# A change to a kernel

A Trainium2 kernel in raw Bass. Each change is traced through the code before it is run; then its result is given, and at the end why.

## The inputs

From the reference program:

~~~python
D_MODEL = 1024
BATCH = 1
SEQ = 256
DEPTH = 2
HEAD_DIM = 64
NA_HEADS = 8
DIFF_HEADS = 4
GQA_Q_HEADS = 8
GQA_KV_HEADS = 2
BRANCH_WIDTH = 512
N_BRANCHES = 3
D_FF = 2816
GRID_W = 64
NA_WIN_ROWS = 8
NA_WIN_COLS = 16
WINDOW = 128
BLOCK = 128
T5_BUCKETS = 32
T5_MAX_DIST = 128
T5_HEADS = DIFF_HEADS + GQA_Q_HEADS
NEG_INF = -1e30
EPS = 1e-6
PROJ_SPLITS = (
    NA_HEADS * HEAD_DIM, NA_HEADS * HEAD_DIM, NA_HEADS * HEAD_DIM,
    DIFF_HEADS * 2 * HEAD_DIM, DIFF_HEADS * 2 * HEAD_DIM, DIFF_HEADS * 2 * HEAD_DIM,
    GQA_Q_HEADS * HEAD_DIM, GQA_KV_HEADS * HEAD_DIM, GQA_KV_HEADS * HEAD_DIM,
)
W_IN_COLS = sum(PROJ_SPLITS)
PROJ_OFFSETS = tuple(sum(PROJ_SPLITS[:i + 1]) for i in range(len(PROJ_SPLITS) - 1))
CHUNK = 64
N_MEM = 256
N_A_LAYERS = DEPTH // 2
N_B_LAYERS = DEPTH - N_A_LAYERS
MAIN_WIDTH = 3 * D_MODEL // 4
MEM_WIDTH = D_MODEL // 4
MIX_WIDTH = MAIN_WIDTH + MEM_WIDTH
HG_HEAD_DIM = 128
HG_HEADS = MAIN_WIDTH // HG_HEAD_DIM
MEM_HEADS = 4
def setup_inputs(seed=0):
    out = dict(first_inputs(seed))
    for name, value in second_inputs(seed + 1).items():
        if name != "x":
            out[name + "_2"] = value
    return out
def setup_inputs(seed=0):
    import zlib
    import numpy as np
    out = dict(_drawn_inputs(seed))
    spreads = {}
    factors = {'b_gate': 8.0,
     'na_rpb': 3.627,
     'diff_subln_g': 3.693,
     'gqa_sink': 8.0,
     'ffn1_norm_2': 4.724,
     'mix_norm_2': 3.891,
     'mem_norm_2': 8.0,
     'mem_q_gain_2': 8.0,
     'mem_k_gain_2': 8.0,
     'hgrn_o_gain_2': 5.566,
     'fox_q_gain_2': 25.037,
     'kv_norm_2': 8.0,
     'fox_f_bias_2': 5.952,
     'fox_k_gain_2': 21.96,
     'ffn2_norm_2': 5.561}
    for name, (base, spread) in spreads.items():
        noise = np.random.default_rng([zlib.crc32(name.encode()), seed]).standard_normal(out[name].shape)
        drawn = base * np.exp(spread * noise) if base else spread * noise
        out[name] = __import__('jax').numpy.asarray(drawn.astype(out[name].dtype))
    for name, factor in factors.items():
        out[name] = (out[name] * factor).astype(out[name].dtype)
    return out
~~~

## The kernel

This version passes the check below. Parts that the changes do not touch are left out, as marked.

~~~python
import math
from contextlib import ExitStack
import numpy as np
import concourse.bass as bass
from concourse import mybir
F32 = mybir.dt.float32
F32R = mybir.dt.float32r
ALU = mybir.AluOpType
ACT = mybir.ActivationFunctionType
AX_X = mybir.AxisListType.X
P = 128
D_MODEL = 1024
SEQ = 256
DEPTH = 2
D_FF = 2816
KT = D_MODEL // P
FT = D_FF // P
TT = SEQ // P
HD = 64
# ... lines 20 to 22 left out
GRID_W = 64
RING = 4
SLOT = 16 * P
# ... lines 26 to 30 left out
R_BG, R_LB, R_HG, R_SUB, R_MQ, R_MK, R_FQ, R_FK, R_FB, R_BOTH, R_EPS = 0, 48, 54, 55, 57, 59, 61, 62, 63, 64, 72
# ... lines 32 to 50 left out
    first = np.clip(col - 8, 0, GRID_W - 16)
# ... lines 52 to 76 left out
        self.fill = [0] * 8
        self.o = 0
        self.link = 0
# ... lines 80 to 91 left out
def mixed_transformer(nc, A, C, out):
# ... lines 93 to 131 left out
    HEADS = 6
# ... lines 133 to 137 left out
        before = [("sums", j - 1, 0)] if j else []
# ... lines 139 to 168 left out
    with ExitStack() as ctx:
        def sb(name, shape, dt=F32):
            return ctx.enter_context(nc.sbuf_tensor(name, shape, dt))
        def sem(name):
            return ctx.enter_context(nc.semaphore(name))
        ring_base = (nc.sbuf_base + 31) // 32 * 32
        sb("weights", [P, RING * SLOT + 8])
        raw = nc.alloc_sbuf_tensor_at("raw", [P, RING, SLOT], F32, offset=ring_base)
        wlo = nc.alloc_sbuf_tensor_at("wlo", [P, RING, SLOT], F32R, offset=ring_base)
        whi = sb("whi", [P, RING, SLOT], F32R)
        xT = sb("xT", [P, KT, SEQ])
# ... lines 180 to 182 left out
        tick = sb("tick", [P, 2])
        accT = sb("accT", [P, 2, 2, SEQ])
# ... lines 185 to 188 left out
        memk = sb("memk", [P, DEPTH, 2, SEQ])
# ... lines 190 to 213 left out
        K = 1024
# ... lines 215 to 255 left out
        hS = at("hS", 54 * K + 256, [P, TT, P])
        hdiag = at("hdiag", 75 * K + 512, [P, TT, HD])
        hcross = at("hcross", 55 * K + 256, [P, P])
# ... lines 259 to 276 left out
        ps = ctx.enter_context(nc.psum_tensor("ps", [P, 8, 512], F32))
# ... lines 278 to 283 stand in the diff
        acc_copied = sem("acc_copied")
        summed = sem("summed")
        acc_free = sem("acc_free")
        z_post = sem("z_post")
        gate_done = sem("gate_done")
        x_ready = sem("x_ready")
# ... lines 290 to 296 left out
        filled = [sem(f"filled{i}") for i in range(8)]
        drained = [sem(f"drained{i}") for i in range(8)]
# ... lines 299 to 302 left out
        hx_ready, hs_ready = sem("hx_ready"), sem("hs_ready")
        ho_sq, ho_lo, ho_rs, ho_n = sem("ho_sq"), sem("ho_lo"), sem("ho_rs"), sem("ho_n")
        hl_hi, seg_ready = sem("hl_hi"), sem("seg_ready")
        hs_half, hn_rs, hn_mul, hg_mul = sem("hs_half"), sem("hn_rs"), sem("hn_mul"), sem("hg_mul")
# ... lines 307 to 316 left out
        mk_sq, mk_rs = sem("mk_sq"), sem("mk_rs")
        small_exp = sem("small_exp")
        nat_turned, t5_done = sem("nat_turned"), sem("t5_done")
        lb_ready, fz_ready, fz_log, fl_ready = sem("lb_ready"), sem("fz_ready"), sem("fz_log"), sem("fl_ready")
        gate_out, gate_in = sem("gate_out"), sem("gate_in")
        blk_ready, o_low, o_high, out_sem = sem("blk_ready"), sem("o_low"), sem("o_high"), sem("out_sem")
        dve_link = sem("dve_link")
        block = ctx.enter_context(nc.Block())
        vecs = [(0, R_NORM, 0, A["norm_g"].rearrange("l j (k p) -> (l j k) p", p=P)),
# ... lines 326 to 367 left out
        def _(sp):
            n = Place()
            def load(g, r, src):
# ... lines 371 to 377 stand in the diff
                if kind not in SLOTS:
                    continue
                if kind == "ffn":
# ... lines 381 to 384 left out
                    ring_loop(sp, FT // 2, pair)
# ... lines 386 to 388 left out
                else:
                    for s in range(SLOTS[kind]):
                        load(n.g + s, (n.g + s) % RING, slot_sources(kind, arg[0] if arg else 0, s))
                        if kind == "start" and s == 2:
                            sp.dma_start(natl[:, 1], A["x"][0].rearrange("(t p) d -> p t d", p=P)).then_inc(nat_in[1], 16)
                            sp.dma_start(cst[:, C_BLK:C_SEG], C[:, C_BLK:C_SEG]).then_inc(cst_in, 16)
                        if kind == "start" and s == 3:
                            sp.dma_start(hot[:, :], C[:, C_HOT:C_END]).then_inc(hot_in, 16)
                n.g += SLOTS[kind]
            sp.wait_ge(blk_ready, 1)
            for k in range(4):
                for q in range(4):
                    dst = bass.AP(out.tensor, k * P + 32 * q, [[D_MODEL, 32], [32 * D_MODEL, SEQ // 32], [1, 32]])
                    sp.dma_start(dst, oblk[32 * q:32 * q + 32, k, :].rearrange("p (c j) -> p c j", j=32)).then_inc(out_sem, 16)
            rows_of = out[0].rearrange("(t p) d -> p t d", p=P)
            for pair in range(2):
                part_ = slice(SEQ * pair, SEQ * pair + SEQ)
                for t, done in ((1, o_high), (0, o_low)):
                    sp.wait_ge(done, pair + 1)
                    sp.dma_start(rows_of[:, t, 512 + SEQ * pair:512 + SEQ * pair + SEQ], onat[:, t, part_]).then_inc(out_sem, 16)
            sp.wait_ge(out_sem, 16 * (16 + 2 * TT))
        @block.gpsimd
        def _(pool):
# ... lines 412 to 436 left out
            for kind, *arg in PLAN:
                if kind == "mix":
                    l = arg[0]
                    for u, (what, j, _) in enumerate(MIX_UNITS):
                        for c in range(1 if what == "diff" else 2):
# ... lines 442 to 457 left out
                            else:
                                head = j - 4 if what == "diff" else 4 + 2 * (j - 8) + c
# ... lines 460 to 477 left out
        def _(pe):
# ... lines 479 to 612 left out
            for kind, *arg in PLAN:
                if kind == "start":
# ... lines 615 to 660 left out
                    def later_vectors():
                        pe.wait_ge(x_ready, 4)
# ... lines 663 to 679 left out
                elif kind == "ffn":
# ... lines 681 to 695 left out
                        for m in range(2):
                            slot(n.g + 2 + 2 * i + m, n.g + 2 + 2 * j + m, n.e + 2 + 2 * i + m, n.e + m, h)
# ... lines 698 to 711 stand in the diff
                        return ps[:, 2 * ((n.e + nt // 2) % 2) + nt % 2 if nt < 4 else nt, :]
                    for s in range(FT // 2):
                        weights(n.g + s)
                        r = (n.g + s) % RING
                        if s == 0:
                            for m in range(2):
                                pe.wait_ge(summed, n.e - 1 + m)
                                for k in range(4):
# ... lines 720 to 722 left out
                                    last = product([down(nt) for nt in nts], r, [k * 512 + nt * P for nt in nts], act[:, k, :],
                                                   k == 0, False)
                        elif s == 5:
                            pe.wait_ge(act_lo, FT // 2 * (n.f + 1))
                            for nt in range(0, KT, 2):
# ... lines 728 to 736 stand in the diff
                                                   nt >= 4 and kk == 0, nt < 4 and kk == 1)
                                if nt < 4:
                                    last.then_inc(down_done, 1)
# ... lines 740 to 746 stand in the diff
                                                   act[:, 16 + kk, :], False, kk == 3)
                                if nt == 0:
                                    last.then_inc(down_done, 1)
                        else:
                            for kk in range(4):
                                k = 4 * (s % 6) + kk if s < 5 else 4 * (s - 6) + kk
                                if s < 5 and k % 2 == 0:
# ... lines 754 to 762 stand in the diff
                                    gate_totals()
                        last.then_inc(slot_done, 1)
# ... lines 765 to 767 left out
                elif kind == "mix":
                    e0 = n.e
                    turned_fill = {}
                    def logits(b):
                        pe.wait_ge(acc_free, e0 + {"na": 4, "diff": 10, "gqa": 15}[BATCHES[b][0][0]])
                        for i in range(2):
                            u = 2 * b + i
                            keys = kdup[:, (u - 8) // 2, :] if u >= 8 else qk[:, u, 1, :]
                            for c in range(2):
                                rows_ = slice(HD * c, HD * c + HD)
# ... lines 778 to 1151 left out
        def _(act_e):
# ... lines 1153 to 1160 left out
            def split(g, gr):
                if isinstance(g, int) and g >= TOTAL:
                    return
                act_e.wait_ge(raw_in[gr % RING], 4 * g + (16 - 4 * (gr % RING)))
                if not isinstance(g, int) or g >= RING:
                    act_e.wait_ge(slot_done, g - (RING - 1))
                fn(whi[:, gr % RING, :], raw[:, gr % RING, :], ACT.Copy).then_inc(hi_done, 1)
# ... lines 1168 to 1204 left out
            def token_out(g, bank, dst, scales):
# ... lines 1206 to 1208 left out
                last.then_inc(acc_copied, 1)
            def rsqrt(dst, srcs, width, drains, done):
                load_roots()
                for b, (d, src) in zip(drains, srcs):
                    act_e.wait_ge(filled[b], n.fill[b])
                    fn(d, src, ACT.Ln, bias=epsc[:, 0:1], scale=1.0 / width).then_inc(drained[b], 1)
# ... lines 1215 to 1230 left out
            def rows_out(dst, src, b=6, scale=1.0):
                n.use(b)
                act_e.wait_ge(filled[b], n.fill[b])
                fn(dst, src, ACT.Copy, scale=scale).then_inc(drained[b], 1)
# ... lines 1235 to 1240 left out
            for kind, *arg in PLAN:
                if kind == "start":
# ... lines 1243 to 1247 left out
                    def mem_pair(l, j):
# ... lines 1249 to 1251 left out
                        for i in range(2):
                            k = 2 * j + i
# ... lines 1254 to 1274 stand in the diff
                    copy_out(0, 0, 0, 0)
                    token_sums(0, range(1, 2))
                    token_sums(1)
                    load_roots()
                    fn(ssq[:, :], ssq[:, :], ACT.Ln, bias=epsc[:, 0:1], scale=1.0 / D_MODEL).then_inc(ssq_done, 1)
# ... lines 1280 to 1284 left out
                    guard[0] = (acc_free, 1)
# ... lines 1286 to 1289 left out
                    guard[0] = (acc_free, 3)
# ... lines 1291 to 1298 left out
                    act_e.wait_ge(acc_free, 3)
                    fn(qm[:, 1], memk[:, 1], ACT.Square).then_inc(mk_sq, 1)
# ... lines 1301 to 1308 left out
                elif kind == "norm":
                    act_e.wait_ge(slot_done, n.g)
# ... lines 1311 to 1513 left out
                elif kind == "hgrn":
                    def head(what, hh, t):
                        if what == "turn":
                            n.use(2)
                            act_e.wait_ge(filled[2], n.fill[2])
                            fn(hlh[:, hh % 2].rearrange("p a n -> p (a n)"), ps[:, 2, 0:SEQ], ACT.Copy).then_inc(hl_hi, 1)
                        elif what == "decay":
                            if table[0] == "sigmoid":
                                load_roots()
                            for b in range(2):
                                n.use(4 + b)
                                act_e.wait_ge(filled[4 + b], n.fill[4 + b])
                                if t == b == 0:
                                    act_e.wait_ge(lf_done, hh // 2 + 1)
                                    fn(hX[:, hh % 2, 0, :], hlf[:, hh // 2 % 2, hh % 2, :], ACT.Exp)
                                l0 = 4 if t else 1
                                fn(hX[:, hh % 2, l0:4 * t + 4, b * P:(b + 1) * P],
                                   ps[:, 4 + b, 0:(4 * t + 4 - l0) * P].rearrange("p (a n) -> p a n", n=P),
                                   ACT.Exp).then_inc(drained[4 + b], 1)
# ... lines 1533 to 1540 stand in the diff
                            act_e.wait_ge(filled[b], n.fill[b])
                            root = hroot if hh // 2 == 1 else sq[:, 6:8, :]
                            if hh == 4:
                                act_e.wait_ge(hn_mul, 1)
                            fn(sq[:, hh, :], ps[:, b, P:3 * P], ACT.Copy)
                            fn(root[:, hh % 2, :], ps[:, b, P:3 * P], ACT.Square).then_inc(drained[b], 1)
                        else:
                            root = hroot if hh == 1 else sq[:, 6:8, :]
                            flat = root[:, :, :].rearrange("p a n -> p (a n)")
                            b = norm_bank(hh)
                            n.use(b)
                            rsqrt(flat, [(flat, ps[:, b, :])], P, [b], hn_rs)
                    def mem(what, u):
# ... lines 1554 to 1566 left out
                        elif what == "values":
                            act_e.wait_ge(filled[MEM_VALUES], n.use(MEM_VALUES))
                            fn(yh[:, 6:8, 0:SEQ], ps[:, MEM_VALUES, :].rearrange("p (a n) -> p a n", a=2), ACT.Copy).then_inc(y_hi, 1)
                    def turn_at(s, p):
                        for what, z in hgrn_order(s)[p]:
                            if what != "head":
# ... lines 1573 to 1579 stand in the diff
                    for s in range(13):
                        if s < 2:
                            split(n.g + s + 2, n.g + s + 2)
                        if s == 0:
# ... lines 1584 to 1589 stand in the diff
                        def logs():
                            act_e.wait_ge(f_gate, hp + 1)
                            fn(hlf[:, hp % 2], hlf[:, hp % 2], ACT.Ln).then_inc(lf_done, 1)
# ... lines 1593 to 1600 stand in the diff
                            fn(dst, t, ACT.Sigmoid if part == 0 else ACT.Tanh).then_inc(z_post, 1)
                            table[0] = "sigmoid" if part == 0 else "tanh"
# ... lines 1603 to 1741 left out
        def _(dve):
            n = Place()
            v = nc.vector
            def link(ins):
                n.link += 1
                ins.then_inc(dve_link, 1)
                dve.wait_ge(dve_link, n.link)
            def split(g, gr):
                if isinstance(g, int) and g >= TOTAL:
                    return
                dve.wait_ge(hi_done, g + 1)
                v.tensor_tensor(wlo[:, gr % RING, :], raw[:, gr % RING, :], whi[:, gr % RING, :].bitcast(F32), ALU.subtract)\
                    .then_inc(lo_done, 1)
            def acc(er):
                return ps[:, 2 * (er % 2):2 * (er % 2) + 2, 0:SEQ]
            def add_up(dst, c, e, er, cr=None, scaled=True, root=None):
                dve.wait_ge(acc_copied, c + 1)
                v.tensor_tensor(dst, acc(er), accT[:, (c if cr is None else cr) % 2], ALU.add).then_inc(summed, 1)
                dve.wait_ge(summed, e + 1)
                if not scaled:
                    return
                if root is None:
                    dve.wait_ge(rstd_ready, n.n)
                v.tensor_tensor(dst, dst, rstd2 if root is None else root, ALU.mult).then_inc(acc_free, 1)
            def token_taken(c, e):
                dve.wait_ge(acc_copied, c + 1)
                dve.wait_ge(summed, e)
                v.memset(tick[:, 0:1], 0.0).then_inc(summed, 1)
                dve.wait_ge(acc_free, e)
                v.memset(tick[:, 1:2], 0.0).then_inc(acc_free, 1)
# ... lines 1772 to 1778 left out
            def sum_squares(j, weighted=False):
                n.squares += 1
                dve.wait_ge(sq_ready, n.squares)
                if weighted:
                    for i in range(2):
                        k = 2 * j + i
                        if j == 0:
                            ins = v.tensor_scalar(sqw[:, i, :], sq[:, k, :], gain(1, R_BOTH + k), None, ALU.mult)
                        else:
                            ins = v.scalar_tensor_tensor(sqw[:, i, :], sq[:, k, :], gain(1, R_BOTH + k), sqw[:, i, :], ALU.mult, ALU.add)
# ... lines 1789 to 1804 left out
            def small_vectors():
# ... lines 1806 to 1831 left out
                for l in range(DEPTH):
                    lam_init = 0.8 - 0.6 * math.exp(-0.3 * l)
                    link(v.tensor_tensor(lamw[:, l, 4:5], lamw[:, l, 3:4], lamw[:, l, 2:3], ALU.subtract))
                    link(v.tensor_scalar(lamw[:, l, 4:5], lamw[:, l, 4:5], -lam_init, None, ALU.add))
            for kind, *arg in PLAN:
                if kind == "start":
# ... lines 1838 to 1845 left out
                    def take(j):
                        dve.wait_ge(nat_turned, 4 + j + 1)
                        v.tensor_copy(xT[:, 2 * j:2 * j + 2, :].rearrange("p a n -> p (a n)"), ps[:, 4 + j, :]).then_inc(x_ready, 1)
                    dve.wait_ge(gm_turned, 1)
                    v.tensor_copy(gmem[:, :], ps[:, 3, 0:16]).then_inc(gm_in, 1)
# ... lines 1851 to 1860 stand in the diff
                        mem_pair(0, j)
                    quarter(0, 0)
                    mem_pair(0, 3)
                    for q in range(1, 4):
                        quarter(0, q)
                    for q in range(4):
                        quarter(1, q)
# ... lines 1868 to 1870 left out
                    dve.wait_ge(acc_copied, 1)
                    v.tensor_tensor(memk[:, 0], acc(0), accT[:, 0], ALU.add).then_inc(summed, 1)
# ... lines 1873 to 1877 left out
                    for i in range(4):
# ... lines 1879 to 1884 stand in the diff
                    v.tensor_copy(rstd[:, 0:SEQ], ps[:, 3, SEQ:]).then_inc(rstd_ready, 1)
                    n.n = 1
                    dve.wait_ge(rstd_ready, 1)
                    rstdm2 = bass.AP(rstdm[:, :].tensor, rstdm[:, :].offset, [rstdm[:, :].ap[0], [0, 2], [1, SEQ]])
# ... lines 1889 to 1902 stand in the diff
                    n.use(5)
                    dve.wait_ge(filled[5], 1)
                    v.scalar_tensor_tensor(t5s[0:12, :], ps[0:12, 5, :], 1.0 / SCALE, hot[0:12, 512:1024],
                                           ALU.mult, ALU.add).then_inc(t5_done, 1)
# ... lines 1907 to 1909 left out
                    token_taken(3, 3)
# ... lines 1911 to 1923 left out
                elif kind == "ffn":
# ... lines 1925 to 1928 left out
                    def pair(i, j):
                        g, gr = n.g + 2 * i, n.g + 2 * j
                        add_up(b1, n.c + 2 * i + 1, n.e + 2 * i + 1, n.e + 1, n.c + 1)
                        dve.wait_ge(acc_free, n.e + 2 * i + 2)
# ... lines 1933 to 1947 left out
                    if arg[0] == 6:
                        dve.wait_ge(fz_log, 3)
                        v.tensor_tensor_scan(fz[:, 0, :], fz[:, 2, :], fz[:, 1, :], 0.0, ALU.add, ALU.subtract).then_inc(fl_ready, 1)
# ... lines 1951 to 1954 left out
                    def gate_rows(heads):
                        for hh in heads:
                            ins = v.scalar_tensor_tensor(fb[:, 0, hh, :], fb[:, 1, hh, :], fdn[:, 1, hh:hh + 1], caus[:, 0, :],
# ... lines 1958 to 1966 left out
                    for s in range(FT // 2):
# ... lines 1968 to 1986 left out
                        if arg[0] == 4 and 1 <= s <= 4:
                            dve.wait_ge(final_rstd, 1)
                            for k in (2 * s - 2, 2 * s - 1):
                                ins = v.scalar_tensor_tensor(xT[:, k, :], xT[:, k, :], gain(0, R_FINAL + k), rstdf[:, :],
                                                             ALU.mult, ALU.mult)
                            ins.then_inc(x_ready, 1)
                            n.x += 1
# ... lines 1994 to 2005 stand in the diff
                                else:
                                    dve.wait_ge(slot_done, n.g + s + 1)
                                b = 2 * ((n.e + j) % 2) if j < 2 else 2 * j
                                x2 = xT[:, 2 * j:2 * j + 2, :]
                                t = accT[:, j % 2]
                                link(v.scalar_tensor_tensor(t, ps[:, b:b + 2, SEQ:], 0.5, x2, ALU.mult, ALU.add))
                                v.scalar_tensor_tensor(x2, ps[:, b:b + 2, 0:SEQ], 0.5, t, ALU.mult, ALU.add).then_inc(x_ready, 1)
                            if arg[0] == 7 and s == 5:
                                dve.wait_ge(x_ready, n.x + 2)
                                v.transpose(oblk[:, :, :].rearrange("p k n -> p (k n)"), xT[:, 0:4, :].rearrange("p k n -> p (k n)")).then_inc(blk_ready, 1)
# ... lines 2016 to 2023 left out
                elif kind == "mix":
                    l = arg[0]
                    turned_last = {}
                    def reduce(b):
                        for i in range(2):
                            kind, j, _ = BATCHES[b][i]
                            for c in range(2):
# ... lines 2031 to 2046 left out
                                for a in range(TT):
                                    ins = v.tensor_tensor_reduce(Lmix[:, i, c, a, :], ps[:, bank, a * SEQ:(a + 1) * SEQ], toeplitz(r, a),
                                                                 -SCALE, 3e38, ALU.add, ALU.min, m[:, a:a + 1])
                                ins.then_inc(drained[bank], 1)
                                if kind == "gqa":
                                    head = 2 * (j - 8) + c
# ... lines 2053 to 2056 left out
                    def scale(b):
                        for i in range(2):
# ... lines 2059 to 2067 left out
                            for c in range(1 if kind == "diff" else 2):
                                for a in range(TT):
                                    ins = v.tensor_scalar(Lmix[:, i, c, a, :], Lmix[:, i, c, a, :], r[:, c, a:a + 1], None, ALU.mult)
                            if kind == "diff":
                                link(ins)
                                for a in range(TT):
                                    ins = v.scalar_tensor_tensor(Lmix[:, i, 0, a, :], Lmix[:, i, 1, a, :], r[:, 1, a:a + 1],
# ... lines 2075 to 2176 left out
                elif kind == "out":
# ... lines 2178 to 2223 left out
                    if arg[0] == 3:
                        dve.wait_ge(summed, n.e + 4)
                        v.memset(ssum[:, 0, 0, :], 0.0).then_inc(acc_free, 11)
# ... lines 2227 to 2229 left out
                elif kind == "hgrn":
                    def head(what, hh, t):
# ... lines 2232 to 2237 left out
                        elif what == "decay":
# ... lines 2239 to 2244 left out
                            for lv in range(4 * t, 4 * t + 4):
                                w = 1 << lv
                                if lv == 0:
                                    v.tensor_tensor(hX[:, hh % 2, 0, :], hX[:, hh % 2, 0, :], hq[:, hh, :], ALU.mult)
                                    continue
                                d = hX[:, hh % 2, lv, :].rearrange("p (b s j) -> p b s j", s=2, j=w)
                                kq = bass.AP(flat.tensor, flat.offset, [flat.ap[0], [2 * w, P // w], [6 * SEQ + w, 2], [1, w]])
                                ins = v.tensor_tensor(d, d, kq, ALU.mult)
                            ins.then_inc(hx_ready, 1)
                        elif what == "scores":
# ... lines 2255 to 2258 left out
                            v.tensor_copy(hS[0:HD, a:a + m, HD:], ps[0:HD, 6 + a:6 + a + m, 7 * HD:])
# ... lines 2260 to 2262 left out
                            ins = v.tensor_reduce(hdiag[:, a:a + m, :], hmul[:, a:a + m, :].rearrange("p t (l n) -> p t n l", l=7), AX_X, ALU.add)
                            if m == TT:
                                ins.then_inc(drained[top], 1)
                                dve.wait_ge(drained[top], n.fill[top])
# ... lines 2267 to 2279 stand in the diff
                            n.use(sums_bank(hh))
                        else:
                            n.use(norm_bank(hh))
                    def normed(p):
                        dve.wait_ge(hn_rs, p + 1)
                        root = hroot if p == 1 else sq[:, 6:8, :]
                        pair = sq[:, 2 * p:2 * p + 2, :]
                        v.scalar_tensor_tensor(pair, pair, gain(1, R_HG), root[:, :, :], ALU.mult, ALU.mult).then_inc(hn_mul, 1)
                    def mem(what, u):
# ... lines 2289 to 2299 left out
                        elif what == "scale":
# ... lines 2301 to 2304 left out
                            for c in range(2):
                                for a in range(TT):
                                    ins = v.tensor_scalar(Lh[:, u, c, a, :], Lh[:, u, c, a, :], r[:, c, a:a + 1], None, ALU.mult)
                            ins.then_inc(p_ready, 1)
# ... lines 2309 to 2319 left out
                    def turn_at(s, p):
                        for what, z in hgrn_order(s)[p]:
                            if what != "head":
                                mem(what, z)
                            else:
                                for w in head_work(z):
                                    head(*w)
                    def y_gates(p):
                        dve.wait_ge(z_post, n.post0 + 7 + p)
                        gate = hg[:, 2 * p:2 * p + 2, :]
                        link(v.scalar_tensor_tensor(gate, gate, 1.0, accT[:, p % 2], ALU.add, ALU.mult))
                    def y_gated(p):
                        pair = sq[:, 2 * p:2 * p + 2, :]
                        dve.wait_ge(hn_mul, p + 1)
                        v.tensor_tensor(pair, pair, hg[:, 2 * p:2 * p + 2, :], ALU.mult).then_inc(hg_mul, 1)
                    def y_lower(p):
# ... lines 2336 to 2338 left out
                        v.tensor_tensor(yb[:, :, SEQ:], sq[:, 2 * p:2 * p + 2, :], yb[:, :, 0:SEQ].bitcast(F32), ALU.subtract)\
# ... lines 2340 to 2346 stand in the diff
                            v.memset(hS[HD:, :, 0:HD], 0.0)
                            split(n.g + 2, n.g + 2)
                        for p in range(3):
                            if s > 2:
                                split_at(s, p)
                            turn_at(s, p)
# ... lines 2353 to 2362 stand in the diff
                        src = ps[:, 2 * s:2 * s + 2, 0:SEQ] if s < 2 else ps[:, s % 2, :].rearrange("p (a n) -> p a n", a=2)
                        if s == 11:
                            turn_at(s, 3)
                        dve.wait_ge(slot_done, n.g + s + 1)
# ... lines 2367 to 2369 left out
                        if s and part == 1:
# ... lines 2371 to 2373 left out
                            last.then_inc(summed, 1)
                        elif part >= 2 and s:
                            v.scalar_tensor_tensor(dst, src, 0.5, rstd2, ALU.mult, ALU.mult).then_inc(summed, 1)
                        else:
                            v.tensor_tensor(dst, src, rstd2, ALU.mult).then_inc(summed, 1)
# ... lines 2379 to 2384 left out
                        if part == 2 and s:
                            dve.wait_ge(z_post, n.post)
                            q_ = hq[:, 2 * hp:2 * hp + 2, :]
                            link(v.scalar_tensor_tensor(q_, q_, 1.0, t, ALU.add, ALU.mult))
# ... lines 2389 to 2392 left out
                        if s and part == 0:
                            dve.wait_ge(z_post, n.post)
                            for i in range(2):
                                hh = 2 * hp + i
                                link(v.tensor_scalar(t[:, i, :], t[:, i, :], lbc[:, 3, hh:hh + 1], lbc[:, 2, hh:hh + 1],
                                                     ALU.mult, ALU.add))
                            v.tensor_scalar(hk[:, 2 * hp:2 * hp + 2, :], t, -1.0, 1.0, ALU.mult, ALU.add)
                            v.tensor_scalar(hlf[:, hp % 2], t, 1e-18, None, ALU.max).then_inc(f_gate, 1)
                        if s == 1:
                            qk_norm(hqm[:, :, :], gain(1, R_MQ))
# ... lines 2403 to 2409 stand in the diff
                            split_at(s, 3)
                    normed(2)
                    y_gated(2)
                    v.memset(ssum[:, 0, 0, :], 0.0).then_inc(acc_free, 13)
# ... lines 2414 to 2418 left out
                elif kind == "kv":
                    for s in range(7):
# ... lines 2421 to 2424 left out
                        if s < 3:
                            add_up(fk[:, 2 * s:2 * s + 2, :], c, e, e)
                        elif s < 6:
                            token_taken(c, e)
                        else:
                            dve.wait_ge(acc_copied, c + 1)
                            v.tensor_tensor(fz[:, 0, :], ps[:, 2 * (e % 2) + 1, 0:SEQ], accT[:, c % 2, 1, :], ALU.add).then_inc(summed, 1)
                            dve.wait_ge(summed, e + 1)
                            v.tensor_tensor(fz[:, 0, :], fz[:, 0, :], rstd[:, 0:SEQ], ALU.mult).then_inc(acc_free, 1)
                            dve.wait_ge(acc_free, e + 1)
                            v.tensor_scalar(fz[:, 0, :], fz[:, 0, :], gain(1, R_FB), None, ALU.add).then_inc(fz_ready, 1)
# ... lines 2436 to 2442 left out
                elif kind == "fox":
                    p0 = n.post
                    turned_fill = {}
                    def logits(u):
# ... lines 2447 to 2449 left out
                        for c in range(2):
# ... lines 2451 to 2461 left out
                            for a in range(TT):
                                m = P if a else SEQ
                                ins = v.tensor_tensor_reduce(Lf[:, u % 2, c, a, 0:m], ps[:, b, a * SEQ:a * SEQ + m],
# ... lines 2465 to 2467 left out
                    def scaled(u):
# ... lines 2469 to 2478 left out
                        for c in range(2):
                            for a in range(TT):
                                m = P if a and FOX_UNITS[u][0] == "fox" else SEQ
                                pt = Lf[:, u % 2, c, a, 0:m]
                                ins = v.tensor_scalar(pt, pt, r[:, c, a:a + 1], None, ALU.mult)
# ... lines 2484 to 2568 left out
~~~

## The check

Each version is built for the chip and then run in the instruction-level simulator with its race detector on. The run must end, and the outputs must be finite and agree with the reference within bounds. A version can fail by a data race, a semaphore race, a deadlock, NaN or inf, wrong values, a read of memory that it has not written, or a refusal by the build. The simulator fills memory that was never written with NaN and refuses most reads of bytes that still belong to an earlier tile. The race detector takes semaphore waits and drains, with what follows from them, as order. Queue order serves between TensorE's matmuls and transposes, except in the row-tile case below; on another engine it does not order a compute instruction's write after an earlier compute instruction's read, whatever the distance. It also counts as data races, when nothing orders them, two engines on one PSUM bank and 32-partition quadrant, reads included; two matmuls from different row tiles of one tiling mode into one bank and quadrant; and two Pool instructions in which different Q7 cores both read or both write the same 16 partitions, the cores being counted from each operand's start partition. A wait on an engine's compute instruction covers its earlier compute instructions. Most reads of SBUF or PSUM bytes last written under another tensor's name are refused, padding included.

## Change 1, to the kernel above

~~~diff
--- before.py
+++ after.py
@@ -278,6 +278,7 @@
         ident, blk, pre, one = (cst[:, c:c + P] for c in (C_ID, C_BLK, C_PRE, C_ONE))
         gain = lambda tile, row: cols[:, tile, row:row + 1]
         raw_in = [sem(f"raw_in{i}") for i in range(RING)]
+        raw_part = [sem(f"raw_part{i}") for i in range(6)]
         hi_done, lo_done = sem("hi_done"), sem("lo_done")
         hi_part, lo_part = sem("hi_part"), sem("lo_part")
         slot_done = sem("slot_done")
@@ -371,7 +372,11 @@
                 if not isinstance(g, int) or g >= RING:
                     sp.wait_ge(slot_done, g - (RING - 1))
                 dst = raw[:, r, :].rearrange("p (k n) -> p k n", k=src.shape[1])
-                sp.dma_start(dst, src).then_inc(raw_in[r], 16)
+                if isinstance(g, int) and g < 2:
+                    for q in range(4):
+                        sp.dma_start(dst[:, 2 * q:2 * q + 2], src[:, 2 * q:2 * q + 2]).then_inc(raw_in[g] if q == 3 else raw_part[3 * g + q], 16)
+                else:
+                    sp.dma_start(dst, src).then_inc(raw_in[r], 16)
             sp.dma_start(cst[:, C_ID:C_ID + P], C[:, C_ID:C_ID + P]).then_inc(id_in, 16)
             sp.dma_start(natl[:, 0], A["mem_2"][0].rearrange("(t p) d -> p t d", p=P)).then_inc(nat_in[0], 16)
             for kind, *arg in PLAN:
@@ -698,14 +703,14 @@
                     ring_loop(pe, FT // 2 - 1, pair)
                     n.g += FT
                     n.e += FT
-                    def last_rows(kks, width, first, last):
+                    def last_rows():
                         for nt in (6, 7):
-                            for kk, k in kks:
-                                w = slice(kk * width + (nt if width == D_MODEL else nt - 4) * P, kk * width + (nt if width == D_MODEL else nt - 4) * P + P)
-                                mm(ps[:, nt, 0:SEQ], whi[:, r, w], act[:, k, 0:SEQ], start=first and kk == 0, stop=False, skip_group_check=True)
-                                mm(ps[:, nt, 0:SEQ], whi[:, r, w], act[:, k, SEQ:], start=False, stop=False, skip_group_check=True)
-                                ins = mm(ps[:, nt, 0:SEQ], wlo[:, r, w], act[:, k, 0:SEQ], start=False, stop=last and kk == 3, skip_group_check=True)
-                            if last and nt == 6:
+                            for kk in range(4):
+                                w = slice(kk * 512 + (nt - 4) * P, kk * 512 + (nt - 3) * P)
+                                mm(ps[:, nt, 0:SEQ], whi[:, r, w], act[:, 16 + kk, 0:SEQ], start=False, stop=False, skip_group_check=True)
+                                mm(ps[:, nt, 0:SEQ], whi[:, r, w], act[:, 16 + kk, SEQ:], start=False, stop=False, skip_group_check=True)
+                                ins = mm(ps[:, nt, 0:SEQ], wlo[:, r, w], act[:, 16 + kk, 0:SEQ], start=False, stop=kk == 3, skip_group_check=True)
+                            if nt == 6:
                                 ins.then_inc(down_done, 1)
                         return ins
                     def down(nt):
@@ -728,9 +733,6 @@
                                 for b in range(4, 8):
                                     if nt == 4 and n.fill[b]:
                                         pe.wait_ge(drained[b], n.fill[b])
-                                if arg[0] == 7 and nt == 6:
-                                    last = last_rows([(kk, 20 + kk) for kk in range(2)], D_MODEL, True, False)
-                                    continue
                                 for kk in range(2):
                                     last = product([down(nt), down(nt + 1)], r,
                                                    [kk * D_MODEL + nt * P, kk * D_MODEL + (nt + 1) * P], act[:, 20 + kk, :],
@@ -740,7 +742,7 @@
                         elif s == 10:
                             for nt in (0, 2):
                                 if arg[0] == 7 and nt == 2:
-                                    last = last_rows([(kk, 16 + kk) for kk in range(4)], 512, False, True)
+                                    last = last_rows()
                                     continue
                                 for kk in range(4):
                                     last = product([down(4 + nt), down(5 + nt)], r, [kk * 512 + nt * P, kk * 512 + (nt + 1) * P],
@@ -754,9 +756,6 @@
                                     pe.wait_ge(act_lo, FT // 2 * n.f + k // 2 + 1)
                                 b0 = 0 if s < 5 else 4
                                 for nt in (0, 2):
-                                    if arg[0] == 7 and s > 5 and nt == 2:
-                                        last = last_rows([(kk, k)], 512, False, False)
-                                        continue
                                     last = product([down(b0 + nt), down(b0 + nt + 1)], r,
                                                    [kk * 512 + nt * P, kk * 512 + (nt + 1) * P], act[:, k, :], False, False)
                                 if arg[0] == 6 and (s, kk) == (1, 1):
@@ -1254,21 +1253,22 @@
                             last = fn(hm[:, l, k, 0:SEQ], ps[:, 4 + j, i * SEQ:(i + 1) * SEQ], ACT.Copy,
                                       scale=gmem[:, KT * l + k:KT * l + k + 1])
                         last.then_inc(h_hi, 1)
-                    def first_quarter(q):
+                    def quarter(g, q):
                         part_ = slice(512 * q, 512 * q + 512)
-                        act_e.wait_ge(raw_in[0], 16)
-                        fn(whi[:, 0, part_], raw[:, 0, part_], ACT.Copy).then_inc(hi_done if q == 3 else hi_part, 1)
+                        act_e.wait_ge(raw_in[g] if q == 3 else raw_part[3 * g + q], 16)
+                        fn(whi[:, g, part_], raw[:, g, part_], ACT.Copy).then_inc(hi_done if q == 3 else hi_part, 1)
                     token_sums(0, range(1))
                     act_e.wait_ge(gm_in, 1)
                     mem_pair(0, 0)
                     mem_pair(0, 1)
-                    first_quarter(0)
+                    quarter(0, 0)
                     mem_pair(0, 2)
-                    first_quarter(1)
+                    quarter(0, 1)
                     mem_pair(0, 3)
-                    first_quarter(2)
-                    first_quarter(3)
-                    split(1, 1)
+                    quarter(0, 2)
+                    quarter(0, 3)
+                    for q in range(4):
+                        quarter(1, q)
                     for j in range(4):
                         mem_pair(1, j)
                     split(2, 2)
@@ -1533,8 +1533,18 @@
                         elif what == "scores":
                             for t_ in t:
                                 n.use(6 + t_)
+                            if hh == HEADS - 1:
+                                a = t[0]
+                                act_e.wait_ge(hs_half, a + 1)
+                                fn(hS[HD:, a, HD:], hdiag[HD:, a, :], ACT.Copy)
+                                last = fn(hS[0:HD, a, 0:HD], hdiag[0:HD, a, :], ACT.Copy)
+                                if a:
+                                    last.then_inc(hs_ready, 1)
                         elif what == "cross":
                             n.use(2)
+                            if hh == HEADS - 1:
+                                act_e.wait_ge(filled[2], n.fill[2])
+                                fn(hcross[:, :], ps[:, 2, SEQ:SEQ + P], ACT.Copy).then_inc(drained[2], 1)
                         elif what == "sums":
                             b = sums_bank(hh)
                             n.use(b)
@@ -1573,7 +1583,8 @@
                                 mem(what, z)
                             else:
                                 for w in head_work(z):
-                                    head(*w)
+                                    if w != ("sums", HEADS - 1, 0):
+                                        head(*w)
                     def y_upper(p):
                         act_e.wait_ge(hg_mul, p + 1)
                         fn(yh[:, 2 * p:2 * p + 2, 0:SEQ], sq[:, 2 * p:2 * p + 2, :], ACT.Copy).then_inc(y_hi, 1)
@@ -1584,6 +1595,8 @@
                             mean_log()
                             mean_root()
                         for p in range(3):
+                            if (s, p) == (12, 1):
+                                split(n.g + 15, n.g + 15)
                             turn_at(s, p)
                         hp, part = ((s - 1) // 3, (s - 1) % 3) if s < 10 else (s - 10, 3)
                         t = accT[:, 1 if part == 2 else s % 2 if part == 3 else 0]
@@ -1593,8 +1606,8 @@
                         if s in (5, 6, 8, 9, 11):
                             turn_at(s, 3)
                         if s == 12:
-                            split(n.g + 15, n.g + 15)
                             y_upper(1)
+                            head("sums", HEADS - 1, 0)
                         if s and part != 1:
                             act_e.wait_ge(summed, n.e + s + 1)
                             dst = t if part == 0 else (hg if part == 3 else hq)[:, 2 * hp:2 * hp + 2, :]
@@ -1851,10 +1864,10 @@
                     dve.wait_ge(gm_in, 1)
                     def quarter(g, q):
                         part_ = slice(512 * q, 512 * q + 512)
-                        if g or q == 3:
+                        if q == 3:
                             dve.wait_ge(hi_done, g + 1)
                         else:
-                            dve.wait_ge(hi_part, q + 1)
+                            dve.wait_ge(hi_part, 3 * g + q + 1)
                         v.tensor_tensor(wlo[:, g, part_], raw[:, g, part_], whi[:, g, part_].bitcast(F32), ALU.subtract)\
                             .then_inc(lo_done if q == 3 else lo_part, 1)
                     for j in range(3):
@@ -1879,6 +1892,9 @@
                         last = v.tensor_scalar(diag[:, i, :], ident, ssq[:, i:i + 1], None, ALU.mult)
                     last.then_inc(diag_ready, 1)
                     split(3, 3)
+                    dve.wait_ge(acc_copied, 2)
+                    dve.wait_ge(summed, 1)
+                    v.memset(tick[:, 0:1], 0.0).then_inc(summed, 1)
                     n.use(3)
                     dve.wait_ge(filled[3], 1)
                     v.tensor_copy(rstdm[:, :], ps[:, 3, 0:SEQ])
@@ -1889,14 +1905,16 @@
                     v.memset(ssum[:, 0, 0, :], 0.0).then_inc(drained[3], 1)
                     dve.wait_ge(summed, 1)
                     v.tensor_tensor(memk[:, 0], memk[:, 0], rstdm2, ALU.mult).then_inc(acc_free, 1)
-                    token_taken(1, 1)
+                    dve.wait_ge(acc_free, 1)
+                    v.memset(tick[:, 1:2], 0.0).then_inc(acc_free, 1)
                     dve.wait_ge(cols_in, 1)
                     n.h = 2
                     for j in range(4):
                         norm_pair(j, R_NORM)
                     n.h = 3
-                    add_up(memk[:, 1], 2, 2, 2, root=rstdm2)
+                    add_up(memk[:, 1], 2, 2, 2, scaled=False)
                     split(4, 4)
+                    v.tensor_tensor(memk[:, 1], memk[:, 1], rstdm2, ALU.mult).then_inc(acc_free, 1)
                     n.use(6)
                     dve.wait_ge(filled[6], 1)
                     v.tensor_copy(cols[:, 1, :], ps[:, 6, 0:P]).then_inc(drained[6], 1)
@@ -1994,12 +2012,15 @@
                         if s in (5, 10):
                             dve.wait_ge(x_ready, n.x + 2 * (s // 5) - 2)
                             pair = (s // 5 * 2 - 2, s // 5 * 2 - 1)
+                            if arg[0] == 7 and s == 10:
+                                dve.wait_ge(slot_done, n.g + s)
+                                link(v.scalar_tensor_tensor(accT[:, 1], ps[:, 6:8, SEQ:], 0.5, xT[:, 6:8, :], ALU.mult, ALU.add))
                             for j in pair:
                                 if arg[0] == 7 and j == 3:
                                     dve.wait_ge(down_done, 3 * (n.f - 1) + 4)
-                                    v.scalar_tensor_tensor(xT[:, 6, :], ps[:, 6, 0:SEQ], 0.5, xT[:, 6, :], ALU.mult, ALU.add).then_inc(x_ready, 1)
+                                    v.scalar_tensor_tensor(xT[:, 6, :], ps[:, 6, 0:SEQ], 0.5, accT[:, 1, 0, :], ALU.mult, ALU.add).then_inc(x_ready, 1)
                                     dve.wait_ge(slot_done, n.g + s + 1)
-                                    v.scalar_tensor_tensor(xT[:, 7, :], ps[:, 7, 0:SEQ], 0.5, xT[:, 7, :], ALU.mult, ALU.add).then_inc(x_ready, 1)
+                                    v.scalar_tensor_tensor(xT[:, 7, :], ps[:, 7, 0:SEQ], 0.5, accT[:, 1, 1, :], ALU.mult, ALU.add).then_inc(x_ready, 1)
                                     continue
                                 if j < 3:
                                     dve.wait_ge(down_done, 3 * (n.f - 1) + j + 1)
@@ -2267,13 +2288,15 @@
                             else:
                                 n.half += 1
                                 ins.then_inc(hs_half, 1)
-                                dve.wait_ge(hs_half, n.half)
+                                return
                             v.tensor_copy(hS[HD:, a:a + m, HD:], hdiag[HD:, a:a + m, :])
                             last = v.tensor_copy(hS[0:HD, a:a + m, 0:HD], hdiag[0:HD, a:a + m, :])
                             if top == 7:
                                 last.then_inc(hs_ready, 1)
                         elif what == "cross":
                             n.use(2)
+                            if hh == HEADS - 1:
+                                return
                             dve.wait_ge(filled[2], n.fill[2])
                             v.tensor_copy(hcross[:, :], ps[:, 2, SEQ:SEQ + P]).then_inc(drained[2], 1)
                         elif what == "sums":
@@ -2340,7 +2363,7 @@
                             .then_inc(y_lo, 1)
                     n.post0, n.half = n.post, 0
                     def split_at(s, p):
-                        if p == (3 if s < 6 or s == 12 else 0 if s % 3 == 0 else 2) and s > 1:
+                        if p == (3 if s < 6 or s == 12 else 0 if s % 3 == 0 else 2) and 1 < s != 11:
                             split(n.g + s + 2, n.g + s + 2)
                     for s in range(13):
                         if s == 0:
@@ -2353,10 +2376,10 @@
                             if (s, p) == (11, 0):
                                 y_gates(0)
                                 y_gated(0)
-                            if (s, p) == (12, 0):
-                                y_gated(1)
                             if (s, p) == (12, 1):
                                 y_lower(0)
+                                y_gates(1)
+                                y_gated(1)
                         hp, part = ((s - 1) // 3, (s - 1) % 3) if s < 10 else (s - 10, 3)
                         t = accT[:, 1 if part == 2 else s % 2 if part == 3 else 0]
                         dst = hqm[:, :, :] if s == 0 else t
@@ -2403,7 +2426,7 @@
                         if s in (8, 11):
                             normed((s - 8) // 3)
                         if s == 11:
-                            y_gates(1)
+                            split(n.g + 13, n.g + 13)
                         if s == 12:
                             y_gates(2)
                         if 2 < s < 6:
~~~

### Trace

1. Hunks in order.
- `raw_part`: six new semaphores.
- SP `load`: slots 0 and 1 come in as four DMAs each. q 0 to 2 increment `raw_part[3*g+q]`, q 3 increments `raw_in[g]`.
- PE `last_rows`: now only the s == 10 form, writing `ps[:, 6]` and `ps[:, 7]`, columns 0:SEQ. The calls at s == 5 and s > 5 become plain `product` calls.
- ACT start: `quarter(g, q)` replaces `first_quarter` and `split(1, 1)`, with `hi_part` now up to 6.
- ACT hgrn: head 5's `hS` and `hcross` copies come here; its "sums" work moves after `y_upper(1)`; `split(n.g + 15)` moves to (12, 1).
- DVE start: `quarter` waits on `hi_part` 3g+q+1, `token_taken(1, 1)` is cut in two, and the scaling of `memk[:, 1]` moves after `split(4, 4)`.
- DVE ffn 7, s == 10: a new pre-add reads `ps[:, 6:8, SEQ:]` and writes `accT[:, 1]`.
- DVE hgrn: head 5's copies removed; `y_gates(1)`/`y_gated(1)` at (12, 1); the split of slot 13 at the end of s == 11.

2. Quartered loads. SLOT is 2048 floats. With k = 8 the inner n is 256, so `dst[:, 2*q:2*q+2]` covers 512 floats, the same range as `part_`. (`slot_sources` is left out, so k = 8 for the first two slots is not visible.) ACT waits `raw_part[0..2]` then `raw_in[0]`, then `raw_part[3..5]` then `raw_in[1]`, each at 16. Each DMA in flight has its own semaphore, which is what the Trainium skill asks for in its DMA page. `raw_in[1]` still gets one 16 for slot 1, so a later `split` of g = 5 waits 4*5 + 12 = 32, as two fills give. Closed.

3. `hi_part`. ACT increments it three times for g = 0 (1, 2, 3), then `hi_done` to 1, then 4, 5, 6 and `hi_done` to 2. DVE waits 3g+q+1: 1, 2, 3 and 4, 5, 6; its q == 3 waits `hi_done` 1 and 2. DVE overwrites `raw` through `wlo` only after ACT has read the same quarter, and the DMAs still running fill other quarters. Closed.

4. DVE start. `summed` goes to 1 with `memk[:, 0]`, to 2 with the early memset (after waits on `acc_copied` 2 and `summed` 1), and to 3 with `add_up(memk[:, 1], 2, 2, 2, scaled=False)`, which waits `summed` 3 before returning. `acc_free` goes 1, 2, 3 in the same order, each preceded by a wait. The `memk[:, 1]` multiply therefore reads landed data. `split(4, 4)`, which waits `hi_done` 5, now sits before `acc_free` 3: could ACT need that for it? ACT's place for slot 4 lies in lines left out, so this stays undecided.

5. hgrn, head 5. DVE's half-step increments `hs_half` to 1 and 2 after `hdiag[:, a]` and returns. ACT waits `hs_half` a + 1, copies the two diagonal blocks, and increments `hs_ready` at a = 1. The earlier `hs_ready` increments by DVE precede `hs_half`, and a wait on an engine's compute instruction covers its earlier compute instructions, so the sixth increment cannot come before the fifth. The upper off-diagonal `hS` copy by DVE also precedes `hs_half`. `hcross` keeps the same `filled[2]` wait and increments the same `drained[2]`. ScalarE may read PSUM and write SBUF. Closed.

6. hgrn, gates. `y_gates(1)` reads `accT[:, 1]`, filled at s = 11 (11 % 2 = 1); s = 12 uses `accT[:, 0]`, so moving it to (12, 1) loses nothing. `y_gated(1)` waits `hn_mul` 2 from `normed(1)` at s = 11. ACT's `y_upper(1)` waits `hg_mul` 2, which DVE gives at (12, 1). No circle shows in the printed lines.

7. ffn 7 on PE. At s == 5 and 6 to 9, banks 6 and 7 now get ordinary products, with one part in 0:SEQ and another in SEQ:. At s == 10, `last_rows()` puts all three products into 0:SEQ of bank 6, then bank 7, so SEQ: is final after slot 9. DVE forms `accT[:, 1]` = 0.5 * SEQ: part + x, and later adds 0.5 * the 0:SEQ part. The arithmetic agrees with the normal branch.

8. Does `accT[:, 1]` collide with the j = 1 use at s == 5? The wait at s = 10 is `x_ready` n.x + 2, which covers the second instruction of j = 1. `link` waits before the result is read. Closed.

9. Banks 6 and 7 between PE and DVE. DVE at s = 10 waits `slot_done` n.g + 10, that is, slot 9 finished, and then reads `ps[:, 6:8, SEQ:]`. That orders the read after PE's earlier writes. What orders PE's next writes after this read? PE's slot 10 runs `weights(n.g + s)`, then nt = 0 into banks 4 and 5 with `last.then_inc(down_done, 1)`, then `last_rows()`, whose first matmul writes `ps[:, 6, 0:SEQ]`. The s == 10 branch is printed whole: no `wait_ge` stands in it. The read's only increment is `dve_link`, which DVE itself waits on.

10. Can `weights` supply the order? It must wait for slot 10's low half, a DVE split. That helps only if the split is issued after the pre-add. The split calls of this loop and the body of `weights` are left out. In the printed loops the splits run ahead of use (`split(n.g + s + 2, n.g + s + 2)`), and `split` returns for g >= TOTAL, which fits a look-ahead past the end. A split of slot 10 after the s = 10 pre-add would have no look-ahead at all. So on the printed lines the order is missing.

11. Different columns do not help. The Trainium skill's PSUM page says TensorE and VectorE on one bank and 32-partition quadrant collide even at disjoint columns. The 24 or so matmuls into banks 4 and 5 give DVE time in practice, but time is not order for the detector. The other reads stay apart: j = 2 takes banks 4 and 5 after `down_done`, and j = 3 takes bank 6 after `down_done` while PE is on bank 7. The new read has no such guard.

12. Weighing. The loads, the `hi_part` counts and the head-5 hand-over close. The place of `split(4, 4)` is only undecided. The fault met on the printed lines is DVE's read of banks 6 and 7 against PE's slot-10 matmuls into the same banks, with a wait before the read and none after it on PE. The forecast is a data race, a PSUM bank conflict; the doubt is the unseen wait inside `weights`.

Verdict before the run: it fails with a data race (chance of passing: 21 in 100).

### Result

The version failed with a data race.

~~~text
PsumBankConflict: PSUM bank conflict (core 0): DVE READ(ps) and the earlier PE WRITE(ps) both use PSUM bank 6, partitions 0-31, and nothing orders them: the earlier instruction is PE instruction #13675 and engine DVE is only synchronized with PE instructions through #13656.
Prior Instruction I-11992 :  PE Matmult out=[dt.float32@ps_set+3072:[[4096, 128], [1, 256]]] in=[dt.float32r@act_69_set+8192:[[11264, 128], [1, 256]], dt.float32r@wlo_50_set+256:[[8192, 128], [1, 128]]] start_tensor_calc=False stop_tensor_calc=False tile_size=(128, 128) tile_position=(0, 0) 
Current Instruction I-18457 : DVE TensorScalarPtr wait:S[slot_done]>=376 out=[dt.float32@accT_set+512:[[1024, 128], [1, 512]]] in=[dt.float32@ps_set+3328:[[4096, 128], [512, 2], [1, 256]], 0.5, dt.float32@xT_set+1536:[[2048, 128], [1, 512]]] op0=AluOpType.mult reverse0=False op1=AluOpType.add reverse1=False apply_transpose=False is_tensor_scalar_addr=False is_scalar_tensor_tensor=True is_tensor_tensor_scan=False negate_second_output=False  update:S[dve_link]++1
~~~

## Trying a fix

Step 9 found this: the pre-add waits `slot_done` 376, covering PE through #13656. #13675 is slot 10's third bank-6 matmul, `wlo` with `act[:, 16]`, in `last_rows`. PE needs a wait on the read there; bank 7 follows behind it.

~~~diff
--- before.py
+++ after.py
@@ -286,4 +286,5 @@
         summed = sem("summed")
         acc_free = sem("acc_free")
+        tail_read = sem("tail_read")
         z_post = sem("z_post")
         gate_done = sem("gate_done")
@@ -743,4 +744,5 @@
                             for nt in (0, 2):
                                 if arg[0] == 7 and nt == 2:
+                                    pe.wait_ge(tail_read, 1)
                                     last = last_rows()
                                     continue
@@ -2015,5 +2017,6 @@
                             if arg[0] == 7 and s == 10:
                                 dve.wait_ge(slot_done, n.g + s)
-                                link(v.scalar_tensor_tensor(accT[:, 1], ps[:, 6:8, SEQ:], 0.5, xT[:, 6:8, :], ALU.mult, ALU.add))
+                                v.scalar_tensor_tensor(accT[:, 1], ps[:, 6:8, SEQ:], 0.5, xT[:, 6:8, :], ALU.mult, ALU.add).then_inc(tail_read, 1)
+                                dve.wait_ge(tail_read, 1)
                             for j in pair:
                                 if arg[0] == 7 and j == 3:
~~~

The pre-add follows slot 9 and increments `tail_read`; PE waits for it before either tail bank is written. No circle shows: the pre-add needs only slot 9, and the `down_done` waits follow it. DVE keeps its own wait before reading `accT[:, 1]`. The new risks are one more semaphore, a left-out wait ahead of the pre-add, and a read in the middle of an accumulation group. The run had already reached the last feed-forward block. Chance of passing: 86 in 100.

The patched version passed the check.

The run confirms that the wait on `tail_read` orders the read of banks 6 and 7 before `last_rows()`, and that nothing hung; the patched version was not run on a chip. The patch cures the fault. It gives up only the overlap of the pre-add with slot 10's writes to those banks; banks 4 and 5 still run ahead. The forecast's "needs only slot 9" leaves out `dve.wait_ge(x_ready, n.x + 2 * (s // 5) - 2)`, which also stands before the pre-add; DVE's own updates at s == 5 satisfy it, so it opens no circle with PE's slot 10.

## Why change 1 failed

The rule is the check's: two engines on one PSUM bank and quadrant need an order, reads included. The Trainium skill's PSUM page states the same for the chip with `PSUM_COLLISION`, so a chip would be harmed whenever the two overlap. Before the change, in this FFN, DVE read bank 6 only after `down_done` of its last matmul and bank 7 after the last `slot_done`; no matmul into either followed its read there.

The trace in hindsight. The forecast was right. Steps 9 and 11 decided it: a wait before the read and none after it on PE, with disjoint columns no help. One statement in step 11 is false: from #13656 to #13675 there are 19 instructions, the last three of them bank 6's first products of slot 10, so at most 16 matmuls go into banks 4 and 5, not "24 or so"; nor did they give DVE time in the run, since PE's #13675 came before the read. Step 2's "the same range as `part_`" rests on k = 8, which the step grants is unseen; the patched version keeps these loads and passes. Step 10 rested on left-out lines, the body of `weights` and the split calls; the message settles it, since PE had issued #13675 with nothing ordering it. Step 4's doubt about `split(4, 4)` rested on left-out lines too; the patched version keeps that order, so it does not hang in the simulator.

To carry over. When another engine's PSUM access is moved in between TensorE's writes to the same bank and quadrant, check for an order on each side, from waits or what follows from them: that access after the earlier writes, and TensorE's next write after that access, whatever the columns.
